# A change to a kernel

A Trainium2 kernel in raw Bass. Each change is traced through the code before it is run; then its result is given, and at the end why.

## The inputs

From the reference program:

~~~python
D_MODEL = 1024
BATCH = 1
SEQ = 256
DEPTH = 1
RET_HEADS = 4
RET_DK = 64
RET_DV = 128
RET_CHUNK = 128
RET_THETA = 10000.0
MOBA_HEADS = 8
MOBA_DH = 64
MOBA_BLOCK = 256
MOBA_TOPK = 3
MOBA_Q_CHUNK = 16
ROPE_THETA = 500000.0
ROPE_DIM = MOBA_DH // 4
RET_QK_W = RET_HEADS * RET_DK
RET_V_W = RET_HEADS * RET_DV
MOBA_W = MOBA_HEADS * MOBA_DH
D_MIX = RET_V_W + MOBA_W
D_IN = 2 * RET_QK_W + 2 * RET_V_W + 3 * MOBA_W
SPLITS = [int(v) for v in np.cumsum([RET_QK_W, RET_QK_W, RET_V_W, RET_V_W, MOBA_W, MOBA_W])]
N_EXPERTS = 32
TOP_K = 4
D_EXPERT = D_MODEL
SWIGLU_LIMIT = 7.0
SWIGLU_ALPHA = 1.702
MOE_BLOCK = 256
RMS_EPS = 1e-5
GN_EPS = 1e-6
NEG_INF = -1e30
kernel_name = "hybrid_retention_moba_moe_layer"
_drawn_inputs = setup_inputs
def setup_inputs(seed: int = 0) -> dict:
    key = jax.random.key(seed)
    ks = jax.random.split(key, 13)
    f32 = jnp.float32
    nrm = lambda k, shape, scale: jax.random.normal(k, shape, f32) * scale
    return {
        "x": nrm(ks[0], (BATCH, SEQ, D_MODEL), 1.0),
        "norm1_w": 1.0 + nrm(ks[1], (DEPTH, D_MODEL), 0.02),
        "w_in": nrm(ks[2], (DEPTH, D_MODEL, D_IN), D_MODEL ** -0.5),
        "ret_norm_w": 1.0 + nrm(ks[3], (DEPTH, RET_V_W), 0.02),
        "w_out": nrm(ks[4], (DEPTH, D_MIX, D_MODEL), D_MIX ** -0.5),
        "norm2_w": 1.0 + nrm(ks[5], (DEPTH, D_MODEL), 0.02),
        "w_router": nrm(ks[6], (DEPTH, D_MODEL, N_EXPERTS), D_MODEL ** -0.5),
        "b_router": nrm(ks[7], (DEPTH, N_EXPERTS), 0.01),
        "w1": nrm(ks[8], (DEPTH, N_EXPERTS, D_MODEL, 2 * D_EXPERT), D_MODEL ** -0.5),
        "b1": nrm(ks[9], (DEPTH, N_EXPERTS, 2 * D_EXPERT), 0.01),
        "w2": nrm(ks[10], (DEPTH, N_EXPERTS, D_EXPERT, D_MODEL), D_EXPERT ** -0.5),
        "b2": nrm(ks[11], (DEPTH, N_EXPERTS, D_MODEL), 0.01),
        "final_norm_w": 1.0 + nrm(ks[12], (D_MODEL,), 0.02),
    }
def setup_inputs(seed=0):
    import zlib
    import numpy as np
    out = dict(_drawn_inputs(seed))
    spreads = {}
    factors = {'b1': 8.0, 'b2': 8.0, 'final_norm_w': 2.884}
    for name, (base, spread) in spreads.items():
        noise = np.random.default_rng([zlib.crc32(name.encode()), seed]).standard_normal(out[name].shape)
        drawn = base * np.exp(spread * noise) if base else spread * noise
        out[name] = jnp.asarray(drawn.astype(out[name].dtype))
    for name, factor in factors.items():
        out[name] = (out[name] * factor).astype(out[name].dtype)
    return out
~~~

## The kernel

This version passes the check below. Parts that the changes do not touch are left out, as marked.

~~~python
import concourse.bass as bass
from concourse import mybir
from contextlib import ExitStack
F32 = mybir.dt.float32
BF16 = mybir.dt.bfloat16
I32 = mybir.dt.int32
ALU = mybir.AluOpType
ACT = mybir.ActivationFunctionType
AX = mybir.AxisListType
P = 128
SEQ = 256
T = SEQ // P
D = 1024
C = D // P
RET_HEADS, RET_DK, RET_DV = 4, 64, 128
MOBA_HEADS, MOBA_DH, MOBA_ROPE = 8, 64, 16
D_IN = 3072
E = 32
TOPK = 4
F = 1024
SLOTS = 64
ROUNDS = SEQ // SLOTS
BANK = 512
LIMIT, ALPHA = 7.0, 1.702
RMS_EPS, GN_EPS = 1e-5, 1e-6
SLOTS_1M = 24
SLOT_COLS = 2048
PAIRS = SLOTS_1M // 2
WIN_COLS = SLOT_COLS // C
# ... lines 30 to 32 left out
W1_CHUNKS = C // 2
W2_CHUNKS = C // 4
STEP_CHUNKS = W1_CHUNKS + W2_CHUNKS
ROUND_CHUNKS = E * STEP_CHUNKS
PEEL = 7
UNROLL = 12
# ... lines 39 to 45 stand in the diff
WARM_TOPK, WARM_PLACE = 24, 16
WARM_X, WARM_WIN = 26, 12
DGE_SCRATCH = 1024
RQ, RK, RV, RG, MQ, MK, MV = 0, 256, 512, 1024, 1536, 2048, 2560
CHUNK_COL = [MQ, MK, MQ + 256, MK + 256, MV, MV + 256, RQ, RK, RV, RV + 256, RG, RG + 256]
FIRST_ORDER = [0, 1, 2, 3, 4, 5, 10, 11, 6, 8, 7, 9]
WOUT_ORDER = [2, 3, 0, 1]
KEPT_PARTS = [("ident", P), ("slot", 2 * SLOTS), ("row", E)]
HEAD_PARTS = [("before", P), ("causal", P), ("decay", RET_HEADS * SEQ), ("ret_cos", T * RET_DK), ("ret_sin", T * RET_DK),
# ... lines 55 to 58 left out
def col(e):
    return slice(e, e + 1) if isinstance(e, int) else bass.ds(e, 1)
def half_cols(half):
    return slice(half * BANK, (half + 1) * BANK)
def local_expert(i, j):
    return i * UNROLL + j
def step_chunks(j):
    return W1_CHUNKS if j == 0 else W2_CHUNKS if j == E else STEP_CHUNKS
def down_chunk(j, k):
    return k if j == E else k - W1_CHUNKS
def place_in_stream(j, k):
    return k if j == 0 else j * STEP_CHUNKS - W2_CHUNKS + k
def pair_of(j, k):
# ... lines 72 to 78 stand in the diff
    x_v = x.rearrange("b (t p) d -> p (b t) d", p=P)
    out_v = out.rearrange("b (t p) d -> p (b t) d", p=P)
    win_v = w_in.rearrange("l (c p) n -> p (l c) n", p=P)
    wout_v = w_out.rearrange("l (c p) n -> p (l c) n", p=P)
    w1_v = w1.rearrange("l e (q p s) n -> (l e) q p (s n)", p=P, s=2)
    w2_v = w2.rearrange("l e (q p s) n -> (l e) q p (s n)", p=P, s=4)
    ctx = ExitStack()
    with ctx:
        def sb(name, shape, dt=F32):
            return ctx.enter_context(nc.sbuf_tensor(name, shape, dt))
        def sem(name):
            return ctx.enter_context(nc.semaphore(name))
        ctx.enter_context(nc.allow_non_contiguous_dma(reason="norm weights, one element per partition and tile"))
        PS = ctx.enter_context(nc.psum_tensor("PS", [P, 8 * BANK], F32))
        def bank(b, n=1):
            return PS[:, b * BANK:(b + n) * BANK]
        ring = sb("ring", [P, SLOTS_1M, SLOT_COLS])
        cst = sb("cst", [P, KEPT_COLS])
        resid = sb("resid", [P, T, D])
        work = sb("work", [P, 12 * SEQ + 5 * SEQ])
# ... lines 99 to 106 left out
        stat = sb("stat", [P, 64])
# ... lines 108 to 128 left out
        ident, before, causal = (c_at[n] for n in ("ident", "before", "causal"))
# ... lines 130 to 146 left out
        qkT = work[:, 0:12 * SEQ].rearrange("p (i n) -> p i n", n=SEQ)
        prob = work[:, 3072:3840].rearrange("p (s n) -> p s n", s=2)
        n1_rows = work[0:C, 3072:3200]
        probT = ring[:, HEAD_CHUNKS + 6, 0:768].rearrange("p (s n) -> p s n", s=2)
        decayed = prob
        retw = ring[:, HEAD_CHUNKS + 6, 768:1280]
        ret = nat[:, :, RQ:RQ + 512]
        h2T = work[:, 0:2048].rearrange("p (t c n) -> p t c n", t=T, c=C)
        lT = work[:, 3072:3328].rearrange("p (t n) -> p t n", t=T)
# ... lines 156 to 162 stand in the diff
        pickg = work[:, 640:896].rearrange("p (t s) -> p t s", t=T)
        putb = work[:, 896:1152]
        bsel = work[0:2 * E, 1152:1216]
        g_sb = work[:, 1280:1792]
# ... lines 167 to 178 stand in the diff
        cst_in = sem("cst_in")
        ident_in = sem("ident_in")
        n1w_in = sem("n1w_in")
        n1wT_done = sem("n1wT_done")
        win0_in = sem("win0_in")
        small_in = sem("small_in")
        fnw_in = sem("fnw_in")
# ... lines 186 to 191 left out
        sumsq_ready = sem("sumsq_ready")
        var_ready = sem("var_ready")
        std_ready = sem("std_ready")
        rstd_ready = sem("rstd_ready")
# ... lines 196 to 237 left out
        pick_ready = sem("pick_ready")
        pickg_ready = sem("pickg_ready")
        put_done = sem("put_done")
        put_ready = sem("put_ready")
# ... lines 242 to 248 left out
        gh_ready = sem("gh_ready")
        gate_ready = sem("gate_ready")
        lin_ready = sem("lin_ready")
        glin_ready = sem("glin_ready")
        sig_ready = sem("sig_ready")
        act_ready = sem("act_ready")
# ... lines 255 to 260 stand in the diff
        def run_experts(eng, step, r):
            for j in range(PEEL):
                step(r, 0, j)
            with eng.Fori(0, ITERS) as i:
                for j in range(PEEL, PEEL + UNROLL):
                    step(r, i, j)
            step(r, 0, LAST)
            step(r, 0, E)
        def up_done(j, n):
            return n * STEP_CHUNKS + (HEAD_CHUNKS + (W1_CHUNKS if j == 0 else W1_CHUNKS - W2_CHUNKS))
        def down_done(j, n):
            return n * STEP_CHUNKS + (HEAD_CHUNKS + (0 if j == E else W1_CHUNKS))
        block = ctx.enter_context(nc.Block())
        @block.sync
        def _(sp):
            def load_win(j, c0, c1, done):
                dst = ring[:, j, :].rearrange("p (c n) -> p c n", c=C)
                cols = slice(CHUNK_COL[j], CHUNK_COL[j] + WIN_COLS)
                sp.dma_start(dst[:, c0:c1, :], win_v[:, c0:c1, cols]).then_inc(done, 16)
            for half in range(2):
                sp.dma_start(resid[:, 0, half_cols(half)], x_v[:, 0, half_cols(half)]).then_inc(x_in[half], 16)
            load_win(0, 0, C // 2, win0_in)
            sp.dma_start(resid[:, 1, :], x_v[:, 1, :]).then_inc(x_in[2], 16)
            load_win(0, C // 2, C, head_full[0])
            load_win(1, 0, C, head_full[1])
            sp.dma_start(head_cst, consts[:, KEPT_COLS:]).then_inc(cst_in, 16)
            for j in range(2, WIN_CHUNKS):
                load_win(j, 0, C, head_full[j])
            for j, pair in enumerate(WOUT_ORDER):
                s = WIN_CHUNKS + j
                dst = ring[:, s, :].rearrange("p (c n) -> p c n", c=2)
                sp.dma_start(dst, wout_v[:, 2 * pair:2 * pair + 2, :]).then_inc(head_full[s], 16)
            sp.dma_start(cst[:, P:], consts[:, P:KEPT_COLS]).then_inc(small_in, 16)
            for q in range(C // 2):
                sp.dma_start(n2w[:, 2 * q:2 * q + 2], norm2_w[0, 2 * q * P:2 * (q + 1) * P]
                             .rearrange("(p s) -> p s", s=2)).then_inc(small_in, 16)
            sp.dma_start(retw, ret_norm_w.broadcast_to([P, 512])).then_inc(retw_in, 16)
            sp.dma_start(brb, b_router.broadcast_to([P, E])).then_inc(small_in, 16)
            sp.dma_start(wr.rearrange("p (q s) n -> p q (s n)", s=2),
                         w_router.rearrange("l (q p s) n -> p (l q) (s n)", p=P, s=2)).then_inc(small_in, 16)
# ... lines 301 to 307 stand in the diff
            for g in FIRST_ORDER:
                if g == 10:
                    sp.wait_ge(decayed_ready, RET_HEADS)
                    sp.wait_ge(chunk_used, WIN_CHUNKS)
                elif g == 11:
                    sp.wait_ge(probT_ready, MOBA_HEADS)
                    sp.wait_ge(pv_done, 4)
                    sp.wait_ge(ret_done, RET_HEADS)
                    for v in range(2):
                        sp.dma_start(b1_sb[v * E:(v + 1) * E, :], b1[0, :, v * F:(v + 1) * F]).then_inc(late_in, 16)
                    sp.dma_start(b2_sb, b2[0, :, :]).then_inc(late_in, 16)
                    sp.wait_ge(gated, T)
                elif g == 8:
                    sp.wait_ge(retT_done, 2)
                else:
                    sp.wait_ge(chunk_used, min(2 * g + 2, HEAD_CHUNKS))
# ... lines 324 to 327 left out
            def step_loads(r, i, j):
                for k in range(step_chunks(j)):
                    g = place_in_stream(j, k)
                    if g < PAIRS:
                        if isinstance(r, int):
                            continue
                        sp.wait_ge(chunk_used, r * ROUND_CHUNKS + HEAD_CHUNKS)
                    else:
                        sp.wait_ge(chunk_used, r * ROUND_CHUNKS + i * (UNROLL * STEP_CHUNKS)
                                   + (HEAD_CHUNKS + g - PAIRS + 1))
                    load(r, i, j, k)
            run_experts(sp, step_loads, 0)
            sp.wait_ge(most_ready, 1)
            most_v = sp.value_load(most_i[0:1, 0:1], min_val=0, max_val=SEQ)
            with sp.If(most_v > SLOTS):
                with sp.Fori(1, ROUNDS) as r:
                    run_experts(sp, step_loads, r)
                sp.wait_ge(chunk_used, ROUNDS * ROUND_CHUNKS + HEAD_CHUNKS)
# ... lines 346 to 353 stand in the diff
        def _(act):
            act.dma_start(ident, consts[:, 0:P]).then_inc(ident_in, 16)
            act.dma_start(n1_rows, norm1_w.rearrange("l (c p) -> (l c) p", p=P)).then_inc(n1w_in, 16)
            act.wait_ge(warm, 1)
            nc.scalar.activation(stat[:, 63:64], stat[:, 62:63], ACT.Sqrt)
            for t in range(T):
# ... lines 360 to 362 left out
                if t:
                    act.wait_ge(sumsq_ready, t)
                nc.scalar.activation(work[:, 0:D], resid[:, t, :], ACT.Square, scale=1.0 / 32.0,
                                     accum_out=stat[:, t:t + 1]).then_inc(sumsq_ready, 1)
            act.wait_ge(var_ready, 1)
            nc.scalar.activation(stat[:, 4:6], stat[:, 2:4], ACT.Sqrt).then_inc(std_ready, 1)
            def take_proj(j):
                act.wait_ge(chunk_used, j + 1)
                c0 = CHUNK_COL[j]
                for t in range(T):
                    ins = nc.scalar.activation(nat[:, t, c0:c0 + WIN_COLS],
                                               bank(4 + j % 2)[:, t * WIN_COLS:(t + 1) * WIN_COLS], ACT.Copy,
                                               scale=stat[:, 6 + t:7 + t])
                ins.then_inc(nat_ready, 1)
            def exps(g):
                for h in (2 * g, 2 * g + 1):
                    act.wait_ge(negmax_ready, h + 1)
                    for t, (a, b) in enumerate(((0, P), (P, 3 * P))):
                        nc.scalar.activation(prob[:, h % 2, a:b], prob[:, h % 2, a:b], ACT.Exp,
                                             bias=stat[:, 8 + 2 * (h % 2) + t:9 + 2 * (h % 2) + t],
                                             scale=MOBA_DH ** -0.5,
                                             accum_out=stat[:, 12 + 2 * (h % 2) + t:13 + 2 * (h % 2) + t]
                                             ).then_inc(exp_ready, 1)
            act.wait_ge(rstd_ready, 1)
# ... lines 387 to 402 left out
            nc.scalar.activation(gn_rstd[:, :], gn_rstd[:, :], ACT.Sqrt).then_inc(gnstd_ready, 1)
            for t in range(T):
                if t == 1:
                    for b in range(2):
                        act.wait_ge(h2T_done, b + 1)
                        nc.scalar.activation(h2T[:, 0, 4 * b:4 * b + 4, :], bank(b).rearrange("p (c n) -> p c n", c=4),
                                             ACT.Copy).then_inc(h2T0_ready, 1)
                act.wait_ge(x2_ready, t + 1)
                act.wait_ge(sumsq_ready, T + t)
                nc.scalar.activation(dump, resid[:, t, :], ACT.Square, scale=1.0 / 32.0,
                                     accum_out=stat[:, t:t + 1]).then_inc(sumsq_ready, 1)
                act.wait_ge(var_ready, 2 + t)
                nc.scalar.activation(stat[:, 4 + t:5 + t], stat[:, 2 + t:3 + t], ACT.Sqrt).then_inc(std_ready, 1)
            for t in range(T):
                act.wait_ge(top_ready, 1)
                nc.scalar.activation(expl[:, t, :], logits[:, t, 0:E], ACT.Exp,
                                     bias=stat[:, 20 + t:21 + t]).then_inc(topexp_ready, 1)
            def take_rows(n):
# ... lines 421 to 423 left out
                nc.scalar.activation(gx, bank(4), ACT.Copy).then_inc(rows_ready, 1)
            def expert_act(r, i, j):
                n = r * E + local_expert(i, j)
                if j < E:
                    act.wait_ge(gate_ready, n + 1)
# ... lines 429 to 434 stand in the diff
                if j < E:
                    act.wait_ge(actT_done, n + 1)
                    nc.scalar.activation(aT, bank(5).rearrange("p (c n) -> p c n", c=4), ACT.Copy
                                         ).then_inc(actT_ready, 1)
            run_experts(act, expert_act, 0)
            act.wait_ge(most_ready, 1)
            most_v = act.value_load(most_i[0:1, 0:1], min_val=0, max_val=SEQ)
            with act.If(most_v > SLOTS):
# ... lines 443 to 459 stand in the diff
            def link(ins):
                steps[0] += 1
                ins.then_inc(dve_step, 1)
                dve.wait_ge(dve_step, steps[0])
            nc.vector.memset(ones_w[:, :], 1.0).then_inc(warm_w_ready, 1)
            nc.vector.memset(stat[:, 62:63], 1.0).then_inc(warm, 1)
            link(nc.vector.memset(logits, -SENTINEL))
            def w_cols(w, c0):
                return w[:, c0:c0 + 4].unsqueeze(2).broadcast_to([P, 4, P])
            dve.wait_ge(n1wT_done, 1)
            link(nc.vector.tensor_copy(n1w[:, :], bank(6)[:, 0:C]))
            for b in range(4):
                t, c0 = b // 2, 4 * (b % 2)
                dve.wait_ge(xT_done, b + 1)
                nc.vector.tensor_tensor(hT[:, t, c0:c0 + 4, :], bank(b).rearrange("p (c n) -> p c n", c=4),
                                        w_cols(n1w, c0), ALU.mult).then_inc(hT_ready, 1)
            dve.wait_ge(sumsq_ready, T)
            nc.vector.tensor_scalar(stat[:, 2:4], stat[:, 0:2], RMS_EPS, None, ALU.add).then_inc(var_ready, 1)
            dve.wait_ge(std_ready, 1)
            nc.vector.reciprocal(stat[:, 6:8], stat[:, 4:6]).then_inc(rstd_ready, 1)
# ... lines 480 to 482 left out
            def rope(j):
# ... lines 484 to 491 left out
                for t in range(T):
# ... lines 493 to 500 left out
                    ins = nc.vector.tensor_tensor(v[:, :, 0:dim], v[:, :, 0:dim], swapped, ALU.add)
# ... lines 502 to 508 left out
            def mask_max(g):
                for h in (2 * g, 2 * g + 1):
# ... lines 511 to 522 left out
                    nc.vector.tensor_scalar(stat[:, 8 + 2 * (h % 2):10 + 2 * (h % 2)], m, -MOBA_DH ** -0.5, None,
                                            ALU.mult).then_inc(negmax_ready, 1)
            def normalise(g):
                for h in (2 * g, 2 * g + 1):
# ... lines 527 to 532 left out
                    nc.vector.tensor_scalar(prob[:, h % 2, P:3 * P], prob[:, h % 2, P:3 * P], r[:, 1:2], None,
                                            ALU.mult).then_inc(prob_ready, 1)
# ... lines 535 to 539 left out
            def take_pv(g):
                dve.wait_ge(pv_done, g + 1)
                nc.vector.tensor_copy(mixT[:, 4 + g, :], bank(3)[:, 0:SEQ]).then_inc(pv_taken, 1)
# ... lines 543 to 570 left out
            for h in range(RET_HEADS):
# ... lines 572 to 576 left out
                nc.vector.tensor_tensor(decayed[:, h % 2, SEQ:SEQ + P], s[:, SEQ:SEQ + P], decay[:, h, 0:P],
                                        ALU.mult).then_inc(decayed_ready, 1)
# ... lines 579 to 581 left out
            for t in range(T):
                link(nc.vector.tensor_tensor(nat[:, t, RG:RG + 512], nat[:, t, RG:RG + 512], gsig[:, t, :], ALU.mult))
                ins = nc.vector.tensor_tensor(nat[:, t, RG:RG + 512], nat[:, t, RG:RG + 512], retw, ALU.mult)
# ... lines 585 to 595 left out
            nc.vector.tensor_scalar(gn_rstd[:, :], gn[:, :, 1], GN_EPS, None, ALU.add).then_inc(gnvar_ready, 1)
            dve.wait_ge(gnstd_ready, 1)
            link(nc.vector.reciprocal(gn_rstd[:, :], gn_rstd[:, :]))
            for t in range(T):
# ... lines 600 to 605 left out
                nc.vector.tensor_tensor(ret[:, t, :], ret[:, t, :], nat[:, t, RG:RG + 512],
                                        ALU.mult).then_inc(ret_ready, 1)
# ... lines 608 to 612 left out
            nc.vector.tensor_tensor(wr, wr, n2w[:, :].unsqueeze(2).broadcast_to([P, C, E]),
                                    ALU.mult).then_inc(wr_ready, 1)
            def rms_var(t):
                dve.wait_ge(sumsq_ready, T + t + 1)
                nc.vector.tensor_scalar(stat[:, 2 + t:3 + t], stat[:, t:t + 1], RMS_EPS, None,
                                        ALU.add).then_inc(var_ready, 1)
# ... lines 619 to 625 left out
            nc.vector.tensor_tensor(resid[:, 0, :], resid[:, 0, :], bank(2, 2), ALU.add).then_inc(x2_ready, 1)
            rms_var(0)
            rms_reciprocal(0)
            dve.wait_ge(chunk_used, HEAD_CHUNKS)
            nc.vector.tensor_tensor(resid[:, 1, :], resid[:, 1, :], bank(6, 2), ALU.add).then_inc(x2_ready, 1)
# ... lines 631 to 638 left out
            for t in range(T):
                dve.wait_ge(logits_done, t + 1)
                ins = nc.vector.scalar_tensor_tensor(logits[:, t, 0:E], bank(LOGIT_BANK[t])[:, 0:E],
# ... lines 642 to 646 left out
            nc.vector.tensor_scalar(stat[:, 20:22], top[:, :, 0], -1.0, None, ALU.mult).then_inc(top_ready, 1)
# ... lines 648 to 659 left out
            def make_pick(e):
                for t in range(T):
                    ins = nc.vector.tensor_scalar(pick[:, t, :], slot_id[:, 0:SLOTS], place[:, t, col(e)],
                                                  stat[:, 6 + t:7 + t], ALU.is_equal, ALU.mult)
                ins.then_inc(pick_ready, 1)
            def make_pickg(e):
                for t in range(T):
                    ins = nc.vector.tensor_scalar(pickg[:, t, :], slot_id, place[:, t, col(e)], gates[:, t, col(e)],
                                                  ALU.is_equal, ALU.mult)
# ... lines 669 to 672 left out
            def take_gather(n):
                dve.wait_ge(gather_done, n)
                nc.vector.tensor_tensor(gh.rearrange("p (h c) s -> p h c s", h=2),
                                        bank(4).rearrange("p (c h s) -> p h c s", c=4, h=2),
                                        n2w[:, :].rearrange("p (h c) -> p h c", h=2).unsqueeze(3)
                                        .broadcast_to([P, 2, 4, SLOTS]), ALU.mult).then_inc(gh_ready, 1)
# ... lines 679 to 689 stand in the diff
                    make_bsel(e + 1)
                    if j > 0 or not isinstance(r, int):
                        dve.wait_ge(rows_done, n)
                    make_pick(e + 1)
                dve.wait_ge(chunk_used, up_done(j, n))
                nc.vector.tensor_scalar(g_sb, bank(0), LIMIT, None, ALU.min).then_inc(gate_ready, 1)
                nc.vector.tensor_scalar(a_sb, bank(1), LIMIT, -LIMIT, ALU.min, ALU.max).then_inc(lin_ready, 1)
                dve.wait_ge(gate_ready, n + 1)
                dve.wait_ge(lin_ready, n + 1)
                nc.vector.scalar_tensor_tensor(a_sb, a_sb, 1.0, g_sb, ALU.add, ALU.mult).then_inc(glin_ready, 1)
# ... lines 700 to 707 stand in the diff
                link(nc.vector.scalar_tensor_tensor(gates[:, t, 0:E], marked[:, t, 0:E], SENTINEL, expl[:, t, :],
                                                    ALU.is_equal, ALU.mult))
                link(nc.vector.reduce_sum(stat[:, 24 + t:25 + t], gates[:, t, 0:E], AX.X))
                link(nc.vector.reciprocal(stat[:, 26 + t:27 + t], stat[:, 24 + t:25 + t]))
                link(nc.vector.tensor_scalar(gates[:, t, 0:E], gates[:, t, 0:E], stat[:, 26 + t:27 + t], None, ALU.mult))
            def take_gather0(half):
                dve.wait_ge(gather0_done, half + 1)
                return nc.vector.tensor_tensor(gh[:, 4 * half:4 * half + 4, :],
                                               bank(4 + half)[:, 0:4 * SLOTS].rearrange("p (c s) -> p c s", c=4),
                                               n2w[:, 4 * half:4 * half + 4].unsqueeze(2).broadcast_to([P, 4, SLOTS]),
                                               ALU.mult)
# ... lines 719 to 723 left out
            take_gather0(1).then_inc(gh_ready, 1)
# ... lines 725 to 727 left out
            nc.vector.tensor_copy(gatesT, bank(7)[0:E, 0:SEQ]).then_inc(gatesT_ready, 1)
            run_experts(dve, expert_dve, 0)
            most_v = dve.value_load(most_i[0:1, 0:1], min_val=0, max_val=SEQ)
            with dve.If(most_v > SLOTS):
                with dve.Fori(1, ROUNDS) as r:
                    dve.wait_ge(pick_ready, r * E)
                    dve.wait_ge(pickg_ready, r * E)
                    nc.vector.tensor_scalar(place[:, :, :], place[:, :, :], -float(SLOTS), None,
                                            ALU.add).then_inc(place_ready, 1)
                    dve.wait_ge(place_ready, r)
                    dve.wait_ge(bias_done, r * E)
                    make_pick(0)
                    make_bsel(0)
                    take_gather(r * E)
# ... lines 742 to 773 stand in the diff
            def keep_warm(times):
                for _ in range(times):
                    mm(bank(5)[:, 0:P], ones_w[:, :], ones_w[:, :], start=True, stop=True)
            pe.wait_ge(warm_w_ready, 1)
            keep_warm(WARM_X)
            pe.wait_ge(ident_in, 16)
            def transpose_x(t, half):
                pe.wait_ge(x_in[half if t == 0 else 2], 16)
                for c in range(4):
                    cols = slice((4 * half + c) * P, (4 * half + c + 1) * P)
                    last = nc.tensor.transpose(bank(2 * t + half)[:, c * P:(c + 1) * P], resid[:, t, cols], ident)
# ... lines 785 to 787 left out
            nc.tensor.transpose(bank(6)[:, 0:C], n1_rows, ident[0:C, 0:C]).then_inc(n1wT_done, 1)
# ... lines 789 to 796 left out
            def project(j):
# ... lines 798 to 802 left out
                last.then_inc(chunk_used, 1)
            def project_first():
# ... lines 805 to 813 left out
                project_part(0, 1, 0, C).then_inc(chunk_used, 1)
# ... lines 815 to 823 left out
            def scores(g):
                pair = (2 * g, 2 * g + 1)
                rows = [slice(0, 64), slice(64, 128)]
# ... lines 827 to 831 left out
                for h in pair:
                    q, k = qkT[rows[h % 2], 4 + h // 2, :], qkT[rows[h % 2], 8 + h // 2, :]
                    mm(bank(h % 2)[:, P:3 * P], q[:, P:SEQ], k, start=True, stop=True).then_inc(score_done, 1)
# ... lines 835 to 863 left out
            def ret_v(h):
                pe.wait_ge(decayed_ready, h + 1)
                cols = slice(h * RET_DV, (h + 1) * RET_DV)
# ... lines 867 to 915 left out
            def transpose_ret():
                pe.wait_ge(nat_ready, WIN_CHUNKS)
                pe.wait_ge(ret_ready, T)
                for i in range(2):
                    for a in range(2):
                        for t in range(T):
                            cols = (2 * i + a) * P
# ... lines 923 to 926 left out
            for s, pair in enumerate(WOUT_ORDER[0:2]):
# ... lines 928 to 936 left out
                last.then_inc(chunk_used, 1)
# ... lines 938 to 940 left out
            for t in range(T):
                for s in (2, 3):
                    for c in (2 * WOUT_ORDER[s], 2 * WOUT_ORDER[s] + 1):
                        last = wout(s, c, t)
                    if t == T - 1:
                        last.then_inc(chunk_used, 1)
# ... lines 947 to 955 left out
            for t in range(T):
                pe.wait_ge((h2T0_ready, h2T1_ready)[t], 2)
                for c in range(C):
                    g = c % 4
                    last = mm(bank(LT_BANK[t])[g * E:(g + 1) * E, 0:P], wr[:, c, :], h2T[:, t, c, :],
# ... lines 961 to 963 left out
            for t in range(T):
                pe.wait_ge(lT_ready, t + 1)
                mm(bank(LOGIT_BANK[t])[:, 0:E], lT[:, t, :], row_id, start=True, stop=True).then_inc(logits_done, 1)
            keep_warm(WARM_TOPK)
            pe.wait_ge(member_ready, 1)
            mm(bank(2)[:, 0:E], before_w[:, :], member[:, 0, :], start=True, stop=True)
            mm(bank(2)[:, E:2 * E], ones_w[:, :], member[:, 0, :], start=True, stop=False)
            mm(bank(2)[:, E:2 * E], before_w[:, :], member[:, 1, :], start=False, stop=True)
# ... lines 972 to 981 stand in the diff
                    last = mm(out, x_cols(t, c), pick[:, t, :], start=(t == 0), stop=(t == T - 1))
                return last
            def gather_rows(n):
                pe.wait_ge(pick_ready, n + 1)
                for t in range(T):
                    for half in range(2):
                        last = mm(bank(4)[64 * half:64 * half + 64, :], pick[:, t, :], resid[:, t, half_cols(half)],
                                  start=(t == 0), stop=(t == T - 1))
                last.then_inc(rows_done, 1)
            def bias(n):
                pe.wait_ge(bsel_ready, n + 1)
                for v in range(2):
                    for half in range(2):
                        last = mm(bank(v)[64 * half:64 * half + 64, :], bsel[v * E:(v + 1) * E, :],
                                  b1_sb[v * E:(v + 1) * E, half * BANK:(half + 1) * BANK], start=True, stop=False)
                last.then_inc(bias_done, 1)
            def turn_rows(n):
                pe.wait_ge(rows_ready, n)
                gx_v = gx.rearrange("p (q i s) -> p q s i", q=2, s=2)
# ... lines 1001 to 1011 stand in the diff
                for q in range(W1_CHUNKS):
                    d = pair_of(j, q)
                    pe.wait_ge(pair_full[d], pair_count(r, i, j, q))
                    if first and q == W1_CHUNKS // 2:
                        pe.wait_ge(gh_ready, 1)
                        transpose_gates()
                    for c in (2 * q, 2 * q + 1):
                        for v in range(2):
                            for half in range(2):
                                last = mm(bank(v)[64 * half:64 * half + 64, :], gh[:, c, :],
# ... lines 1022 to 1048 stand in the diff
                    pe.wait_ge(gh_ready, n + 1)
# ... lines 1050 to 1080 stand in the diff
                    last = nc.tensor.transpose(bank(7)[0:E, t * P:(t + 1) * P], gates[:, t, 0:E], ident)
                last.then_inc(gatesT_done, 1)
            def add_down_bias():
                pe.wait_ge(gatesT_ready, 1)
                for t in range(T):
                    for half in range(2):
                        mm(bank(2 + 4 * t + half), gatesT[:, t * P:(t + 1) * P], b2_sb[:, half * BANK:(half + 1) * BANK],
                           start=False, stop=False, skip_group_check=True)
            pe.wait_ge(pick_ready, 1)
# ... lines 1090 to 1093 left out
            pe.wait_ge(late_in, 48)
            bias(0)
            run_experts(pe, expert_pe, 0)
            most_v = pe.value_load(most_i[0:1, 0:1], min_val=0, max_val=SEQ)
# ... lines 1098 to 1103 stand in the diff
                    turn_rows(r * E)
                    run_experts(pe, expert_pe, r)
def constants():
    import numpy as np
    f = np.float32
    p = np.arange(P)
    part = {}
    part["ident"] = np.eye(P)
    part["before"] = p[:, None] < p[None, :]
    part["causal"] = np.where(p[None, :] <= p[:, None], 0.0, -1e30)
    log_g = np.log1p(-np.exp2(f(-5.0) - np.arange(RET_HEADS, dtype=f)))
    rel = (np.arange(SEQ)[None, :] - p[:, None]).astype(f)
    dec = np.where(rel >= 0, np.exp(log_g[:, None, None] * np.maximum(rel, 0)), 0) * f(RET_DK ** -0.5)
    part["decay"] = dec.transpose(1, 0, 2).reshape(P, -1)
    part["slot"] = np.tile(np.arange(SLOTS), (P, 2))
    part["row"] = p[:, None] % E == np.arange(E)[None, :]
    for name, dim, theta in (("ret", RET_DK, 10000.0), ("moba", MOBA_ROPE, 500000.0)):
        half = dim // 2
# ... lines 1122 to 1124 left out
        for which, tab in (("cos", np.concatenate([cos, cos], 1)), ("sin", np.concatenate([-sin, sin], 1))):
# ... lines 1126 to 1143 left out
~~~

## The check

Each version is built for the chip and then run in the instruction-level simulator with its race detector on. The run must end, and the outputs must be finite and agree with the reference within bounds. A version can fail by a data race, a semaphore race, a deadlock, NaN or inf, wrong values, a read of memory that it has not written, or a refusal by the build. The simulator fills memory that was never written with NaN and refuses most reads of bytes that still belong to an earlier tile.

## Change 1, to the kernel above

~~~diff
--- before.py
+++ after.py
@@ -39,7 +39,8 @@
 ITERS = (E - PEEL - 1) // UNROLL
 TURNS = UNROLL * STEP_CHUNKS // PAIRS
 LAST = E - 1
-BIAS_STEP = 3
+BIAS_STEP, RESID_STEP = 3, 6
+LAST_PARTS = [(0, 2), (2, 3), (3, 4)]
 assert PEEL + ITERS * UNROLL + 1 == E and TURNS * PAIRS == UNROLL * STEP_CHUNKS
 SENTINEL = 3.0e38
 LT_BANK, LOGIT_BANK = (3, 0), (1, 4)
@@ -72,7 +73,7 @@
     return place_in_stream(j, k) % PAIRS
 def pair_count(r, i, j, k):
     g = place_in_stream(j, k)
-    per_round = len(range(g % PAIRS, ROUND_CHUNKS, PAIRS))
+    per_round = len(range(g % PAIRS, ROUND_CHUNKS - 1, PAIRS))
     return 16 * (r * per_round + i * TURNS + (g // PAIRS + 1))
 def layer_kernel(nc, x, norm1_w, w_in, ret_norm_w, w_out, norm2_w, w_router, b_router,
                  w1, b1, w2, b2, final_norm_w, consts, out):
@@ -156,7 +157,7 @@
         b1_sb = work[0:2 * E, 3328:4352]
         b2_sb = work[2 * E:3 * E, 3328:4352]
         dump = work[:, 2048:2048 + D]
-        dump_end = work[:, 1280:1280 + D]
+        dump_end = work[:, 0:D]
         fnw = ring[:, 2 * (ROUND_CHUNKS % PAIRS), 0:D]
         gh = work[:, 0:512].rearrange("p (c s) -> p c s", c=C)
         pick = work[:, 512:640].rearrange("p (t s) -> p t s", t=T)
@@ -167,12 +168,16 @@
         a_sb = work[:, 1792:2304]
         s_sb = work[:, 2304:2816]
         aT = work[:, 2816:3328].rearrange("p (c n) -> p c n", c=4)
+        aT_last = s_sb.rearrange("p (c n) -> p c n", c=4)
+        put_last = a_sb[:, 0:256]
+        y_last = g_sb
         gx = g_sb
         y_sb = late[:, :]
         scr = sb("scr", [P, 256])
         gsig = nat[:, :, MK:MK + 512]
         gatesT = scr[2 * E:3 * E, 0:SEQ]
         head_full = [sem(f"head_full{s}") for s in range(HEAD_CHUNKS)]
+        last_in = [sem(f"last_in{k}") for k in range(len(LAST_PARTS))]
         pair_full = [sem(f"pair_full{d}") for d in range(PAIRS)]
         chunk_used = sem("chunk_used")
         x_in = [sem(f"x_in{k}") for k in range(T + 1)]
@@ -255,6 +260,8 @@
         actT_done = sem("actT_done")
         actT_ready = sem("actT_ready")
         y_ready = sem("y_ready")
+        fnw_mixed = sem("fnw_mixed")
+        scaled = sem("scaled")
         combined = sem("combined")
         final_ready = sem("final_ready")
         out_ready = sem("out_ready")
@@ -301,7 +308,10 @@
             def load(r, i, j, k):
                 e, d = local_expert(i, j), pair_of(j, k)
                 dst = ring[:, 2 * d:2 * d + 2, :].rearrange("p a n -> p (a n)")
-                if j < E and k < W1_CHUNKS:
+                if j == E and k == W2_CHUNKS - 1:
+                    for part, (a, b) in enumerate(LAST_PARTS):
+                        sp.dma_start(dst[:, a * D:b * D], w2_v[e - 1, k, :, a * D:b * D]).then_inc(last_in[part], 16)
+                elif j < E and k < W1_CHUNKS:
                     sp.dma_start(dst, w1_v[e, k, :, :]).then_inc(pair_full[d], 16)
                 else:
                     sp.dma_start(dst, w2_v[e - 1, down_chunk(j, k), :, :]).then_inc(pair_full[d], 16)
@@ -346,8 +356,8 @@
             sp.wait_ge(chunk_used, ROUND_CHUNKS + HEAD_CHUNKS - PAIRS + 1)
             sp.dma_start(fnw, final_norm_w.rearrange("(a n) -> a n", a=1).broadcast_to([P, D])).then_inc(fnw_in, 16)
             for k in range(2 * T):
-                t, cols = k // 2, half_cols(k % 2)
-                sp.wait_ge(out_ready, k + 1)
+                t, cols = k % 2, half_cols(k // 2)
+                sp.wait_ge((scaled, out_ready)[t], k // 2 + 1)
                 sp.dma_start(out_v[:, t, cols], resid[:, t, cols]).then_inc(out_done, 16)
             sp.wait_ge(out_done, 16 * 2 * T)
         @block.scalar
@@ -429,6 +439,18 @@
                     nc.scalar.activation(s_sb, g_sb, ACT.Sigmoid, scale=ALPHA).then_inc(sig_ready, 1)
                 if j < LAST:
                     take_rows(n + 1)
+                if j == LAST:
+                    act.wait_ge(actT_done, n + 1)
+                    nc.scalar.activation(aT_last, bank(4).rearrange("p (c n) -> p c n", c=4), ACT.Copy
+                                         ).then_inc(actT_ready, 1)
+                    act.wait_ge(chunk_used, down_done(j, n))
+                    nc.scalar.activation(y_sb, bank(5), ACT.Copy).then_inc(y_ready, 1)
+                    return
+                if j == E:
+                    nc.scalar.activation(stat[:, 61:62], stat[:, 62:63], ACT.Sqrt)
+                    act.wait_ge(chunk_used, down_done(j, n))
+                    nc.scalar.activation(y_last, bank(1), ACT.Copy).then_inc(y_ready, 1)
+                    return
                 if j > 0:
                     act.wait_ge(chunk_used, down_done(j, n))
                     nc.scalar.activation(y_sb, bank(5), ACT.Copy).then_inc(y_ready, 1)
@@ -443,17 +465,21 @@
                 with act.Fori(1, ROUNDS) as r:
                     take_rows(r * E)
                     run_experts(act, expert_act, r)
-            nc.scalar.activation(stat[:, 61:62], stat[:, 62:63], ACT.Sqrt)
-            def final_std(t):
+                act.wait_ge(combined, 4 * ROUNDS * E)
+            for t in range(T):
+                act.wait_ge(combined, 4 * E - 2 + 2 * t)
+                if t:
+                    act.wait_ge(sumsq_ready, 2 * T + t)
+                nc.scalar.activation(dump_end, bank(2 + 4 * t, 2), ACT.Square, scale=1.0 / 32.0,
+                                     accum_out=stat[:, 32 + t:33 + t]).then_inc(sumsq_ready, 1)
+            for t in range(T):
                 act.wait_ge(var_ready, 4 + t)
                 nc.scalar.activation(stat[:, 4 + t:5 + t], stat[:, 2 + t:3 + t], ACT.Sqrt).then_inc(std_ready, 1)
-            for k in range(2 * T):
-                act.wait_ge(final_ready, k + 1)
-                act.wait_ge(sumsq_ready, 2 * T + k)
-                nc.scalar.activation(dump_end[:, 0:BANK], resid[:, k // 2, half_cols(k % 2)], ACT.Square,
-                                     scale=1.0 / 32.0, accum_out=stat[:, 32 + k:33 + k]).then_inc(sumsq_ready, 1)
-                if k >= 2:
-                    final_std(k - 2)
+            act.wait_ge(fnw_mixed, 1)
+            act.wait_ge(rstd_ready, 2)
+            for half in range(2):
+                nc.scalar.activation(resid[:, 0, half_cols(half)], resid[:, 0, half_cols(half)], ACT.Copy,
+                                     scale=stat[:, 6:7]).then_inc(scaled, 1)
         @block.vector
         def _(dve):
             steps = [0]
@@ -679,11 +705,14 @@
             def take_put(n):
                 dve.wait_ge(put_done, n)
                 nc.vector.tensor_copy(putb, bank(4)[:, 0:SEQ]).then_inc(put_ready, 1)
+            def take_last_put(n):
+                dve.wait_ge(put_done, n)
+                nc.vector.tensor_copy(put_last, bank(0)[:, 0:SEQ]).then_inc(put_ready, 1)
             def expert_dve(r, i, j):
+                e = local_expert(i, j)
+                n = r * E + e
                 if j == E:
                     return
-                e = local_expert(i, j)
-                n = r * E + e
                 make_pickg(e)
                 if j < LAST:
                     dve.wait_ge(bias_done, n + 1)
@@ -700,8 +729,10 @@
                 dve.wait_ge(glin_ready, n + 1)
                 dve.wait_ge(sig_ready, n + 1)
                 nc.vector.tensor_tensor(a_sb, a_sb, s_sb, ALU.mult).then_inc(act_ready, 1)
-                if j < LAST:
-                    take_gather(n + 1)
+                if j == LAST:
+                    take_last_put(n + 1)
+                    return
+                take_gather(n + 1)
                 take_put(n + 1)
             def softmax(t):
                 dve.wait_ge(topexp_ready, t + 1)
@@ -742,32 +773,22 @@
                     run_experts(dve, expert_dve, r)
                 dve.wait_ge(combined, 4 * ROUNDS * E)
             def final_var(t):
-                dve.wait_ge(sumsq_ready, 2 * T + 2 * t + 2)
-                nc.vector.tensor_scalar(stat[:, 2 + t:3 + t], stat[:, 32 + 2 * t:33 + 2 * t], RMS_EPS,
-                                        stat[:, 33 + 2 * t:34 + 2 * t], ALU.add, ALU.add).then_inc(var_ready, 1)
-            def final_reciprocal(t):
+                dve.wait_ge(sumsq_ready, 2 * T + t + 1)
+                nc.vector.tensor_scalar(stat[:, 2 + t:3 + t], stat[:, 32 + t:33 + t], RMS_EPS, None,
+                                        ALU.add).then_inc(var_ready, 1)
+            dve.wait_ge(pick_ready, E)
+            dve.wait_ge(fnw_in, 16)
+            final_var(0)
+            nc.vector.tensor_tensor(resid[:, 0, :], bank(2, 2), fnw, ALU.mult).then_inc(fnw_mixed, 1)
+            final_var(1)
+            for t in range(T):
                 dve.wait_ge(std_ready, 4 + t)
-                link(nc.vector.reciprocal(stat[:, 6 + t:7 + t], stat[:, 4 + t:5 + t]))
-            def final_norm(t, half):
+                nc.vector.reciprocal(stat[:, 6 + t:7 + t], stat[:, 4 + t:5 + t]).then_inc(rstd_ready, 1)
+            dve.wait_ge(rstd_ready, 3)
+            for half in range(2):
                 cols = half_cols(half)
-                nc.vector.scalar_tensor_tensor(resid[:, t, cols], resid[:, t, cols], stat[:, 6 + t:7 + t],
-                                               fnw[:, cols], ALU.mult, ALU.mult).then_inc(out_ready, 1)
-            dve.wait_ge(pick_ready, E)
-            for k in range(2 * T):
-                t, half = k // 2, k % 2
-                dve.wait_ge(combined, 4 * E - 3 + k)
-                nc.vector.tensor_tensor(resid[:, t, half_cols(half)], resid[:, t, half_cols(half)],
-                                        bank(2 + 4 * t + half), ALU.add).then_inc(final_ready, 1)
-                if k == 2:
-                    final_var(0)
-            final_reciprocal(0)
-            dve.wait_ge(fnw_in, 16)
-            final_norm(0, 0)
-            final_var(1)
-            final_norm(0, 1)
-            final_reciprocal(1)
-            final_norm(1, 0)
-            final_norm(1, 1)
+                nc.vector.scalar_tensor_tensor(resid[:, 1, cols], bank(6 + half), stat[:, 7:8], fnw[:, cols],
+                                               ALU.mult, ALU.mult).then_inc(out_ready, 1)
         @block.tensor
         def _(pe):
             mm = nc.tensor.matmul
@@ -972,10 +993,10 @@
             mm(bank(2)[:, 2 * E:3 * E], ones_w[:, :], member[:, 0, :], start=True, stop=False)
             mm(bank(2)[:, 2 * E:3 * E], ones_w[:, :], member[:, 1, :], start=False, stop=True).then_inc(prefix_done, 1)
             keep_warm(WARM_PLACE)
-            def put_transposes(n):
+            def put_transposes(n, out):
                 pe.wait_ge(pickg_ready, n)
                 for t in range(T):
-                    last = nc.tensor.transpose(bank(4)[:, t * P:(t + 1) * P], pickg[:, t, :], ident)
+                    last = nc.tensor.transpose(out[:, t * P:(t + 1) * P], pickg[:, t, :], ident)
                 last.then_inc(put_done, 1)
             def gather_tile(out, c):
                 for t in range(T):
@@ -1001,11 +1022,11 @@
                 for c in range(4):
                     last = nc.tensor.transpose(bank(4)[:, c * P:(c + 1) * P], gx_v[:, c // 2, c % 2, :], ident)
                 last.then_inc(gather_done, 1)
-            def combine(n, start=False):
-                for t in range(T):
+            def combine(put, y, tiles, start=False):
+                for t in tiles:
                     for half in range(2):
                         rows = slice(64 * half, 64 * half + 64)
-                        last = mm(bank(2 + 4 * t + half), putb[rows, t * P:(t + 1) * P], y_sb[rows, :],
+                        last = mm(bank(2 + 4 * t + half), put[rows, t * P:(t + 1) * P], y[rows, :],
                                   start=start, stop=False, skip_group_check=True)
                         last.then_inc(combined, 1)
             def up(r, i, j, first):
@@ -1022,27 +1043,56 @@
                                           ring[:, 2 * d + c % 2, v * F + half * BANK:v * F + (half + 1) * BANK],
                                           start=False, stop=(c == C - 1))
                     last.then_inc(chunk_used, 1)
-            def down(r, i, j):
-                for k in range(step_chunks(j) - W2_CHUNKS, step_chunks(j)):
-                    d, h = pair_of(j, k), down_chunk(j, k)
-                    pe.wait_ge(pair_full[d], pair_count(r, i, j, k))
-                    for c in range(4):
-                        for half in range(2):
-                            cols = (c % 2) * D + half * BANK
-                            last = mm(bank(5)[64 * half:64 * half + 64, :], aT[:, c, 64 * h:64 * h + 64],
-                                      ring[:, 2 * d + c // 2, cols:cols + BANK],
-                                      start=(h == 0 and c == 0), stop=(h == 1 and c == 3))
-                    last.then_inc(chunk_used, 1)
+            def down_part(j, k, c0, c1, aT_n, out):
+                d, h = pair_of(j, k), down_chunk(j, k)
+                for c in range(c0, c1):
+                    for half in range(2):
+                        cols = (c % 2) * D + half * BANK
+                        last = mm(out[64 * half:64 * half + 64, :], aT_n[:, c, 64 * h:64 * h + 64],
+                                  ring[:, 2 * d + c // 2, cols:cols + BANK],
+                                  start=(h == 0 and c == 0), stop=(h == 1 and c == 3))
+                return last
+            def down(r, i, j, k):
+                pe.wait_ge(pair_full[pair_of(j, k)], pair_count(r, i, j, k))
+                aT_n, out = (aT_last, bank(1)) if j == E else (aT, bank(5))
+                down_part(j, k, 0, 4, aT_n, out).then_inc(chunk_used, 1)
+            def turn_act(n, out):
+                pe.wait_ge(act_ready, n + 1)
+                a_v = a_sb.rearrange("p (i s) -> p s i", s=4)
+                for c in range(4):
+                    last = nc.tensor.transpose(out[:, c * P:(c + 1) * P], a_v[:, c, :], ident)
+                last.then_inc(actT_done, 1)
+            def last_step(r, i):
+                n = r * E + LAST
+                pe.wait_ge(gh_ready, n + 1)
+                up(r, i, LAST, False)
+                pe.wait_ge(put_ready, n)
+                pe.wait_ge(actT_ready, n)
+                down(r, i, LAST, W1_CHUNKS)
+                turn_act(n, bank(4))
+                put_transposes(n + 1, bank(0))
+                down(r, i, LAST, W1_CHUNKS + 1)
+            def end_step(r, i):
+                n = r * E + E
+                pe.wait_ge(y_ready, n - 1)
+                combine(putb, y_sb, (0,))
+                pe.wait_ge(actT_ready, n)
+                down(r, i, E, 0)
+                for part, (c0, c1) in enumerate(LAST_PARTS):
+                    pe.wait_ge(last_in[part], 16 * (r + 1))
+                    last = down_part(E, 1, c0, c1, aT_last, bank(1))
+                last.then_inc(chunk_used, 1)
+                combine(putb, y_sb, (1,))
+                pe.wait_ge(put_ready, n)
+                pe.wait_ge(y_ready, n)
+                combine(put_last, y_last, (0, 1))
             def expert_pe(r, i, j):
+                if j == LAST:
+                    return last_step(r, i)
+                if j == E:
+                    return end_step(r, i)
                 n = r * E + local_expert(i, j)
                 first = isinstance(r, int) and j == 0
-                if j == E:
-                    pe.wait_ge(actT_ready, n)
-                    down(r, i, j)
-                    pe.wait_ge(put_ready, n)
-                    pe.wait_ge(y_ready, n)
-                    combine(n)
-                    return
                 if first:
                     pe.wait_ge(gh0_ready, 1)
                 else:
@@ -1050,31 +1100,32 @@
                 up(r, i, j, first)
                 if j > 0:
                     pe.wait_ge(put_ready, n)
-                if j < LAST:
-                    gather_rows(n + 1)
-                    pe.wait_ge(lin_ready, n + 1)
-                    bias(n + 1)
+                gather_rows(n + 1)
+                pe.wait_ge(lin_ready, n + 1)
+                bias(n + 1)
                 if j > 0:
                     pe.wait_ge(actT_ready, n)
-                    down(r, i, j)
-                if j < LAST:
-                    turn_rows(n + 1)
-                pe.wait_ge(act_ready, n + 1)
+                    for k in range(W1_CHUNKS, STEP_CHUNKS):
+                        down(r, i, j, k)
+                turn_rows(n + 1)
                 if j > 0:
                     pe.wait_ge(y_ready, n)
-                a_v = a_sb.rearrange("p (i s) -> p s i", s=4)
-                for c in range(4):
-                    last = nc.tensor.transpose(bank(5)[:, c * P:(c + 1) * P], a_v[:, c, :], ident)
-                last.then_inc(actT_done, 1)
+                turn_act(n, bank(5))
                 if j > 0:
                     if isinstance(r, int) and j == 1:
                         pe.wait_ge(gatesT_ready, 1)
-                    combine(n, isinstance(r, int) and j == 1)
+                    combine(putb, y_sb, (0, 1), isinstance(r, int) and j == 1)
                 if isinstance(r, int) and j == BIAS_STEP:
                     add_down_bias()
-                if j < LAST:
-                    pe.wait_ge(gh_ready, n + 2)
-                put_transposes(n + 1)
+                if isinstance(r, int) and j == RESID_STEP:
+                    add_resid()
+                pe.wait_ge(gh_ready, n + 2)
+                put_transposes(n + 1, bank(4))
+            def add_resid():
+                for t in range(T):
+                    for half in range(2):
+                        mm(bank(2 + 4 * t + half), ident, resid[:, t, half_cols(half)],
+                           start=False, stop=False, skip_group_check=True)
             def transpose_gates():
                 pe.wait_ge(most_ready, 1)
                 for t in range(T):
@@ -1098,6 +1149,7 @@
             with pe.If(most_v > SLOTS):
                 with pe.Fori(1, ROUNDS) as r:
                     pe.wait_ge(put_ready, r * E)
+                    pe.wait_ge(y_ready, r * E)
                     gather_rows(r * E)
                     pe.wait_ge(lin_ready, r * E)
                     bias(r * E)
~~~

### Trace

1. The diff, hunk by hunk.
- Constants: adds `RESID_STEP = 6` and `LAST_PARTS`. `pair_count` counts over `ROUND_CHUNKS - 1`.
- `dump_end` moves to `work[:, 0:1024]`. Aliases: `aT_last` on `s_sb`, `put_last` on `a_sb[:, 0:256]`, `y_last` on `g_sb`.
- Semaphores: three `last_in`, `fnw_mixed`, `scaled`.
- SP: the last w2 load becomes three DMAs, and the output DMAs are reordered.
- ACT: own branches for `LAST` and `E`, and a final part that squares PSUM banks.
- DVE: `take_last_put` from bank 0, and a new final norm without the residual add.
- PE: `put_transposes`, `combine` and `down` take parameters. `last_step`, `end_step` and `add_resid` are new, and the round loop gains a `y_ready` wait.

2. Stream counts. W1_CHUNKS=4, W2_CHUNKS=2, STEP_CHUNKS=6, ROUND_CHUNKS=192, PAIRS=12, ITERS=2, TURNS=6, and HEAD_CHUNKS is 12+4=16. The split load has g=190+1=191, pair 11. It no longer increments `pair_full[11]`. `range(11, 191, 12)` gives 11..179, 15 loads a round, which matches. Pair 10 keeps 16, since 190 is below 191. In round 1, g=11 waits for 16*(15+1), the 16th increment. No remaining wait asks for g=191. The counts agree.

3. Do the three parts carry the right bytes? `w2_v` has four rows of 1024 per partition. Parts (0,2), (2,3), (3,4) land in flat columns 0:2048, 2048:3072, 3072:4096. `down_part` for c reads `ring[:, 22 + c // 2, (c%2)*D ...]`, which is row c. The waits `last_in[part] >= 16*(r+1)` take each part's full 16, one DMA per semaphore per round. SP waits for 16+191-12+1=196 before overwriting pair 11. Its former user, g=179, brings `chunk_used` to 196. This closes.

4. `chunk_used`. After step 31's up it is 16+4+30*6+4=204, equal to `up_done(31,31)`. Two calls of `down` give 206, equal to `down_done(31,31)`. `end_step` adds one in `down(r, i, E, 0)` and one on the last part: 208, equal to `down_done(32,32)`.

5. Middle step, say n=10. PE does up, waits `put_ready` 10, gathers 11, waits `lin_ready` 11, biases, waits `actT_ready` 10 and runs `down` for k=4,5. It turns rows, waits `y_ready` 10, and inside `turn_act` waits `act_ready` 11. The last two waits only swapped order. ACT's bank 5 copy precedes `y_ready`, so bank 5 is free for the transposes. No wait was lost.

6. `last_step`, n=31. Bank 5: `actT_ready` 31 says ACT copied expert 30's transposes before `down` overwrites them. Bank 4: is it free for `turn_act(31, bank(4))`? Its last reader is `take_put(31)`, and `pe.wait_ge(put_ready, n)` stands before. Bank 0: `put_transposes(32, bank(0))` follows the wait for `act_ready` 32, which follows DVE's reads of banks 0 and 1. That wait also frees bank 1 for the end step.

7. The aliases. `aT_last` overwrites `s_sb` after `actT_done` 32. That comes after `act_ready` 32, whose instruction was the last reader of `s_sb`. `put_last` overwrites `a_sb` after `put_done` 32, and PE issued those transposes after the ones that read `a_sb`. The Trainium skill's TensorE page says matmuls start and complete in program order, so `put_done` covers both. `y_last` overwrites `g_sb` after `chunk_used` 208, past the sigmoid and the `glin` read.

8. Could `y_sb` or `putb` be replaced too early? `y_sb` for expert 30 is written at `chunk_used` 206, after step 30's combine. `end_step` waits `y_ready` 31, and `putb` is covered by `put_ready` 31. DVE's last put goes to `put_last`, so `putb` stays intact for the t=1 combine. The ACT increments of `y_ready` are 31 in `LAST` and 32 in `E`; the last combine waits for 32.

9. Is there a cycle? ACT in `LAST` waits `gate_ready`, `actT_done` 32, then 206. PE reaches 206 needing DVE's `act_ready` and `pickg_ready`, and ACT's sigmoid, which comes earlier. `end_step` needs `y_ready` 31 and `actT_ready` 32, both emitted by then. No cycle.

10. `combined`. Steps 1..30 give 120, then 2 give 122, then 2 give 124, then 4 give 128. ACT's first Square waits for 126: banks 2 and 3 are final, while PE may still write 6 and 7. The second waits for 128. `dump_end` covers `gh`, `pick`, `pickg` and part of `putb`. PE's last read of `putb` is at 124. It stops at column 1024, below `y_last` at 1280 and `put_last` at 1792, which PE still reads. The t=1 Square waits `sumsq_ready` 5 for the dump overlap.

11. Is the residual lost, since the final adds are removed? `add_resid` runs at j=6, inside PEEL=7 and only for integer r, so once. `ident.T @ resid` adds the residual in fp32. Banks 2, 3, 6 and 7 were started at j=1 over all 128 output partitions and 512 columns, so `start=False` accumulates. PE had no later start there. The residual is present once.

12. Final counts. `sumsq_ready` is 4 before, then 5 and 6; `final_var` waits for 5 and 6. `var_ready` is 3 before, then 4 and 5; `std_ready` likewise. `rstd_ready` is waited at 2 and 3. The body of `rms_reciprocal` lies in left-out lines, so whether it increments `rstd_ready` cannot be read; the printed increments give 1, 2, 3.

13. PSUM readers at the end. DVE's `bank(2, 2)` multiply follows `sumsq_ready` 5, after ACT's Square of those banks. ACT may then read 6 and 7: different banks. DVE reads 6 and 7 only after `sumsq_ready` 6. Each DVE operation has one PSUM input. Overwriting `resid[:, 0, :]` follows 126 and so PE's gathers and `add_resid`.

14. Outputs. ACT scales tile 0 after `fnw_mixed` and `rstd_ready` 2. SP's k=0..3 wait `scaled` 1, `out_ready` 1, `scaled` 2, `out_ready` 2, matching tile and half. The product is (sum*fnw)*rstd, the same norm. `fnw` overwrites slot 0 after 197, the use of g=180, and DVE waits `fnw_in`.

15. Extra rounds. `gather_rows` overwrites bank 4 after `actT_ready` r*32 in `end_step`. `bias` overwrites banks 0 and 1 after `put_ready` and the added `y_ready` r*32. `y_last` is rewritten as `gx` only after `rows_done`'s gather, behind PE's combine. The ACT wait for 4*ROUNDS*E keeps the final Squares behind all rounds.

16. Weighing. No printed place leads to a failure. The riskiest access is the Square of banks 2 and 3 with its dump over `putb`, closed by `act.wait_ge(combined, 4 * E - 2 + 2 * t)`. The remaining doubt is the hidden `rstd_ready` history. The forecast is that the version should pass.

Verdict before the run: it passes the check (chance of passing: 86 in 100).

### Result

The version passed the check. It also gave the right result on a Trainium2 chip.

## Why change 1 passed

A near version failed with a data race:

~~~text
RaceCondition: Single-core race (core 0)
WRITE(work) without proper synchronization with prior op READ(work) which is PE instruction #2737, but this WRITE is only synchronized with PE instructions through #2736.
Prior Instruction I-6813 :  PE Matmult out=[dt.float32@PS_set+3072:[[4096, 128], [1, 512]]] in=[dt.float32@work_set+1280:[[4352, 64], [1, 512]], dt.float32@work_set+1920:[[4352, 64], [1, 128]]] start_tensor_calc=False stop_tensor_calc=False tile_size=(64, 128) tile_position=(0, 0)  update:S[combined]++1
[cut]
~~~

From that version to this one:

~~~diff
--- before.py
+++ after.py
@@ -158,5 +158,5 @@
         b2_sb = work[2 * E:3 * E, 3328:4352]
         dump = work[:, 2048:2048 + D]
-        dump_end = work[:, 1280:1280 + D]
+        dump_end = work[:, 0:D]
         fnw = ring[:, 2 * (ROUND_CHUNKS % PAIRS), 0:D]
         gh = work[:, 0:512].rearrange("p (c s) -> p c s", c=C)
@@ -469,4 +469,6 @@
             for t in range(T):
                 act.wait_ge(combined, 4 * E - 2 + 2 * t)
+                if t:
+                    act.wait_ge(sumsq_ready, 2 * T + t)
                 nc.scalar.activation(dump_end, bank(2 + 4 * t, 2), ACT.Square, scale=1.0 / 32.0,
                                      accum_out=stat[:, 32 + t:33 + t]).then_inc(sumsq_ready, 1)
~~~

The riskiest place is the final Square in ACT. Its first trip waits `combined` for 4*32-2 = 126. By then PE has finished tile 0, but may still run the two tile-1 matmuls of `combine(put_last, y_last, (0, 1))`, which bring the count to 127 and 128. They read `y_last` at columns 1280 to 1791 and `put_last` at 1920 to 2047.

The near version had `dump_end = work[:, 1280:1280 + D]`, columns 1280 to 2303, over both. Its message names a PE matmul to PS+3072 (bank 6) that reads work+1280 and work+1920, so t=1, half 0, with PE synchronised only one instruction short. The message does not name the writer; it is likely the first Square.

`dump_end = work[:, 0:D]` ends at column 1023. It covers `gh`, `pick`, `pickg` and part of `putb`, and PE's last read of `putb` is counted at 124. The second Square rewrites the same dump and waits `sumsq_ready` 5; a version without that wait but with the new range is not run.

In the kernel before the change the old range was harmless: its last combine read `putb` and `y_sb`, neither inside it. The deciding rule, from the code and the message: a write needs a wait that covers every earlier reader of its bytes on another engine.

The trace in hindsight. The forecast was right. Step 10 decided it: it counted 122, 124 and 128, put PE's last read of `putb` at 124, and noted that the dump stops below `y_last` and `put_last`, which PE still reads after 126. That is exactly the near version's fault. Step 12 left the `rstd_ready` history open because the body of `rms_reciprocal` is left out; the passing run agrees with the printed counts of 1, 2 and 3.

To carry over. When a change gives a retired buffer a late reader and also lets another engine start its final work at a partial count, compare the column range of every scratch output, discarded ones included, with the reads still outstanding at that count.
